# A change to a kernel

A Trainium2 kernel in raw Bass. Each change is traced through the code before it is run; then its result is given, and at the end why.

## The inputs

From the reference program:

~~~python
D_MODEL = 1024
BATCH = 1
SEQ = 1024
DEPTH = 1
DEC_BATCH = 8
DEC_SEQ = 8
PAST_LEN = 4096
PAGE_SIZE = 128
N_HEADS = 8
HEAD_DIM = 64
N_KV_HEADS = 2
GROUP = N_HEADS // N_KV_HEADS
ATTN_DIM = N_HEADS * HEAD_DIM
KV_DIM = N_KV_HEADS * HEAD_DIM
N_IDX_HEADS = 4
IDX_DIM = 64
TOPK_MAX = 256
CONV_DIM = D_MODEL - ATTN_DIM
CONV_WIDTH = 3
MIX_DIM = ATTN_DIM + CONV_DIM
D_FF = 2816
PLE_DIM = 256
ROPE_THETA = 10000.0
RMS_EPS = 1e-6
Q_BLOCK = 128
_SPLITS = (ATTN_DIM, KV_DIM, KV_DIM, N_IDX_HEADS * IDX_DIM, IDX_DIM, N_IDX_HEADS, CONV_DIM, CONV_DIM, CONV_DIM)
PROJ_DIM = ATTN_DIM + 2 * KV_DIM + N_IDX_HEADS * IDX_DIM + IDX_DIM + N_IDX_HEADS + 3 * CONV_DIM
kernel_name = 'hybrid_dsa_shortconv_macaron_step'
_drawn_inputs = setup_inputs
def setup_inputs(seed: int = 0) -> dict:
    key = jax.random.key(seed)
    ks = jax.random.split(key, 32)
    f32 = jnp.float32
    n_pages = PAST_LEN // PAGE_SIZE
    n_pool = (DEC_BATCH * n_pages * 5) // 4
    def nrm(k, shape, scale):
        return jax.random.normal(k, shape, f32) * scale
    def gain(k, shape):
        return 1.0 + 0.05 * jax.random.normal(k, shape, f32)
    page_table = jax.random.permutation(ks[0], n_pool)[:DEC_BATCH * n_pages].reshape(DEC_BATCH, n_pages).astype(jnp.int32)
    return {
        'x_prompt': nrm(ks[1], (BATCH, SEQ, D_MODEL), 1.0),
        'x_sample': nrm(ks[2], (DEC_BATCH, DEC_SEQ, D_MODEL), 1.0),
        'cache_k': nrm(ks[3], (DEPTH, n_pool, PAGE_SIZE, N_KV_HEADS, HEAD_DIM), 1.0),
        'cache_v': nrm(ks[4], (DEPTH, n_pool, PAGE_SIZE, N_KV_HEADS, HEAD_DIM), 1.0),
        'cache_idx_k': nrm(ks[5], (DEPTH, n_pool, PAGE_SIZE, IDX_DIM), 1.0),
        'state_conv': nrm(ks[6], (DEPTH, DEC_BATCH, CONV_WIDTH - 1, CONV_DIM), 1.0),
        'page_table': page_table,
        'p_prompt': nrm(ks[7], (DEPTH, BATCH, SEQ, PLE_DIM), 1.0),
        'p_sample': nrm(ks[8], (DEPTH, DEC_BATCH, DEC_SEQ, PLE_DIM), 1.0),
        'g_ffn1': gain(ks[9], (DEPTH, D_MODEL)),
        'w1_gate': nrm(ks[10], (DEPTH, D_MODEL, D_FF), D_MODEL ** -0.5),
        'w1_up': nrm(ks[11], (DEPTH, D_MODEL, D_FF), D_MODEL ** -0.5),
        'w1_down': nrm(ks[12], (DEPTH, D_FF, D_MODEL), D_FF ** -0.5),
        'g_mix': gain(ks[13], (DEPTH, D_MODEL)),
        'w_in': nrm(ks[14], (DEPTH, D_MODEL, PROJ_DIM), D_MODEL ** -0.5),
        'conv_w': nrm(ks[15], (DEPTH, CONV_WIDTH, CONV_DIM), CONV_WIDTH ** -0.5),
        'w_out': nrm(ks[16], (DEPTH, MIX_DIM, D_MODEL), MIX_DIM ** -0.5),
        'g_ffn2': gain(ks[17], (DEPTH, D_MODEL)),
        'w2_gate': nrm(ks[18], (DEPTH, D_MODEL, D_FF), D_MODEL ** -0.5),
        'w2_up': nrm(ks[19], (DEPTH, D_MODEL, D_FF), D_MODEL ** -0.5),
        'w2_down': nrm(ks[20], (DEPTH, D_FF, D_MODEL), D_FF ** -0.5),
        'g_ple': gain(ks[21], (DEPTH, D_MODEL)),
        'w_ple_gate': nrm(ks[22], (DEPTH, D_MODEL, D_MODEL), D_MODEL ** -0.5),
        'w_ple_proj': nrm(ks[23], (DEPTH, PLE_DIM, D_MODEL), PLE_DIM ** -0.5),
        'g_final': gain(ks[24], (D_MODEL,)),
    }
def setup_inputs(seed=0):
    import zlib
    import numpy as np
    out = dict(_drawn_inputs(seed))
    spreads = {}
    factors = {'g_ffn2': 3.735, 'g_ple': 7.362}
    for name, (base, spread) in spreads.items():
        noise = np.random.default_rng([zlib.crc32(name.encode()), seed]).standard_normal(out[name].shape)
        drawn = base * np.exp(spread * noise) if base else spread * noise
        out[name] = __import__('jax').numpy.asarray(drawn.astype(out[name].dtype))
    for name, factor in factors.items():
        out[name] = (out[name] * factor).astype(out[name].dtype)
    return out
~~~

## The kernel

This version passes the check below. Parts that the changes do not touch are left out, as marked.

~~~python
import numpy as np
import concourse.bass as bass
from concourse import mybir
from contextlib import ExitStack
f32, f32r, bf16, i32 = mybir.dt.float32, mybir.dt.float32r, mybir.dt.bfloat16, mybir.dt.int32
ALU, ACT, AX = mybir.AluOpType, mybir.ActivationFunctionType, mybir.AxisListType
D, FF = 1024, 2816
SEQ, NB, DT = 1024, 8, 8
T = SEQ + NB * DT
KT, FT = D // 128, FF // 128
PAIRS = FT // 2
PAST, PAGE = 4096, 128
PAGES = PAST // PAGE
NPOOL = NB * PAGES * 5 // 4
TOPK = 256
HALF = PAST // 2
HW = HALF + DT
NS = PAST + DT
CH = [(0, 364), (364, 362), (726, 362)]
N_IN, N_OUT, N_PLE = 21, 8, 8
T_K, T_Q, T_V, T_CONV = 3, 4, 8, 9
NEG = -3.0e38
OFF = -float(2 ** 100)
W_READY = 16 + 1
DVE_LO = {4: 1, 7: 4}
POOL_LO = [kt for kt in range(KT) if kt not in DVE_LO.values()]
def ffn_tail():
    for c in range(3):
        for m in range(KT):
            yield "down", c, m
            if c and m == 1:
                yield "sums", c - 1, 0
            if c and m == 2:
                yield "spread", c - 1, 0
            if c and 3 <= m < 7:
                yield "scale", c - 1, 2 * (m - 3)
                yield "scale", c - 1, 2 * (m - 3) + 1
# ... lines 38 to 55 left out
def first_norm():
    for c in range(3):
        for m in range(KT):
            yield "down", c, m
        yield "sums", c, 0
        yield "spread", c, 0
        for kt in range(KT):
            yield "scale", c, kt
def program(nc, x_in, consts_in, ident_in, sel_in, wg_in, ptab_in, rope_in, w_gu, w_d, w_ring, w_pp,
            idx_pages, kv_pages, p_in, y_out, k_out, v_out, ik_out, conv_out, x_spill, idx_flat):
    ctx = ExitStack()
    with ctx:
        def at(name, shape, dt, offset):
            return nc.alloc_sbuf_tensor_at(name, shape, dt, offset=16512 + offset)
        def sem(name):
            return ctx.enter_context(nc.semaphore(name))
# ... lines 72 to 122 left out
        V = at("V", [128, 8, 128], f32, 178688)
# ... lines 124 to 140 left out
        WT = at("WT", [128, 2, 128], f32, 211328)
        kn = at("kn", [128, NB * DT], f32, 212352)
        idxp = [at(f"idxp{s}", [128, 4, 512], f32, 40960 + 8192 * s) for s in range(2)]
        R = [at(f"R{s}", [128, 2, 512], f32, 57344 + 4096 * s) for s in range(2)]
# ... lines 145 to 151 left out
        qbd = at("qbd", [128, NB, 64], f32, 100512)
        vn = at("vn", [DT, NB, 128], f32, 102560)
        dg = at("dg", [128, 2, 128], f32, 5056)
        kT_hi = at("kT_hi", [128, SEQ], f32r, 165632)
        kT_lo = at("kT_lo", [128, SEQ], f32r, 169728)
        qb_hi = [at(f"qb_hi{s}", [128, 4, 128], f32r, 53760 + 2048 * s) for s in range(2)]
        qb_lo = [at(f"qb_lo{s}", [128, 4, 128], f32r, 57856 + 2048 * s) for s in range(2)]
        inv = at("inv", [128, 128], f32, 53248)
        inv_s = at("inv_s", [128, 64], f32, 209664)
        Sx = [at("Sx0", [128, 1024], f32, 205568), at("Sx1", [128, 1024], f32, 40960)]
        PT = [at("PT0", [128, 8, 128], f32, 45056), at("PT1", [128, 8, 128], f32, 49152)]
        Sa = [at(f"Sa{s}", [64, NS], f32, 40960 + 16416 * s) for s in range(2)]
        K_hi = at("K_hi", [128, PAGES, 128], f32r, 73792)
        PTa = [at(f"PTa{s}", [128, 8, 64], f32, 90688 + 2048 * s) for s in range(2)]
        kvr = [at(f"kvr{s}", [128, PAGES, 256], f32r, 110592 + 32768 * s) for s in range(3)]
        qs_hi = at("qs_hi", [128, NB, 64], f32r, 209920)
        qs_lo = at("qs_lo", [128, NB, 64], f32r, 100512)
        kn_hi = at("kn_hi", [128, NB * DT], f32r, 211968)
        kn_lo = at("kn_lo", [128, NB * DT], f32r, 212352)
        kv = [at(f"kv{s}", [128, PAGES, 256], f32, 110592 + 32768 * s) for s in range(3)]
        pe_raw = at("pe_raw", [128, 2, T], f32, 152576)
        pe_hi = at("pe_hi", [128, 2, T], f32r, 135168)
        pe_lo = at("pe_lo", [128, 2, T], f32r, 143872)
        pp_raw = [at(f"pp_raw{s}", [128, 2, 128], f32, 198208 + 1024 * s) for s in range(2)]
        pp_hi = [at(f"pp_hi{s}", [128, 2, 128], f32r, 200256 + 1024 * s) for s in range(2)]
        pp_lo = [at(f"pp_lo{s}", [128, 2, 128], f32r, 202304 + 1024 * s) for s in range(2)]
        y = at("y", [128, KT, T], f32, 40960)
        ps = ctx.enter_context(nc.psum_tensor("ps", [128, 8, 512], f32))
        gain = lambda k, kt: consts[:, k * KT + kt:k * KT + kt + 1]
        tap = lambda j, w: consts[:, 40 + 3 * j + w:41 + 3 * j + w]
        causal8 = consts[64:128, 52:60]
        def block_cols(b):
            o = 128 * (b * (b + 1) // 2)
            return scores[:, o:o + 128 * (b + 1)]
        def halves(u):
            return 1 if u // 8 < 4 else 2
        def logits(u):
            k = halves(u)
            return ps[:, 2 * (u % 2):2 * (u % 2) + k, 0:128 * (u // 8 + 1) // k]
        def bit_unit(j):
            return 1 + 7 * j // 4
        x_loaded = [sem(f"x_loaded{c}") for c in range(3)]
        consts_loaded, sel_loaded, sel_ready, memset_done = sem("consts_loaded"), sem("sel_loaded"), sem("sel_ready"), sem("memset_done")
        sq_done, ssq_done, sums_done, rms_done, recip_done = sem("sq_done"), sem("ssq_done"), sem("sums_done"), sem("rms_done"), sem("recip_done")
        diag_done, spread_done, xnf_done, xn_hi_done = sem("diag_done"), sem("spread_done"), sem("xnf_done"), sem("xn_hi_done")
        xn_pool, xn_dve = sem("xn_pool"), sem("xn_dve")
        F = []
        for f in range(2):
            F.append({n: sem(f"ffn{f}_{n}") for n in (
                "gu_loaded", "d_loaded", "gu_hi_done", "gu_ready", "d_hi_done", "d_ready", "gate_done", "up_done",
                "silu_done", "hmul_done", "h_hi_done", "h_ready", "down_done", "acc_done")})
        idx_gathered, x_spilled, rope_loaded = sem("idx_gathered"), sem("x_spilled"), sem("rope_loaded")
        wi_loaded = [sem(f"wi_loaded{s}") for s in range(2)]
        wi_hi_done, wi_ready, z_done, z_free = sem("wi_hi_done"), sem("wi_ready"), sem("z_done"), sem("z_free")
        iw_out, iw_done, iw_copied = sem("iw_out"), sem("iw_done"), sem("iw_copied")
        rope_step, rope_dve = sem("rope_step"), sem("rope_dve")
        rope_pstep, rope_pool, conv_step, conv_summed, conv_done = sem("rope_pstep"), sem("rope_pool"), sem("conv_step"), sem("conv_summed"), sem("conv_done")
        idx_mm, idx_relu, idx_acc = sem("idx_mm"), sem("idx_relu"), sem("idx_acc")
        prep_zero, prep_dve, wt_done, wm_t, wm_ready = sem("prep_zero"), sem("prep_dve"), sem("wt_done"), sem("wm_t"), sem("wm_ready")
        kn_ready, qbd_zero, qbd_ready, s0_pad = sem("kn_ready"), sem("qbd_zero"), sem("qbd_ready"), sem("s0_pad")
        v_t, v_copied = sem("v_t"), sem("v_copied")
        idx_loaded = [sem(f"idx_loaded{s}") for s in range(2)]
        si_mm, si_relu, si_w, si_evac = sem("si_mm"), sem("si_relu"), sem("si_w"), sem("si_evac")
        top_step, hits_done = sem("top_step"), sem("hits_done")
        qk_done, inv_done, smax_done, nb_done, exp_done, ri_done, dg_done = sem("qk_done"), sem("inv_done"), sem("smax_done"), sem("nb_done"), sem("exp_done"), sem("ri_done"), sem("dg_done")
        tr_done, pt_done, pv_done, o_done = sem("tr_done"), sem("pt_done"), sem("pv_done"), sem("o_done")
        att_hi_done, k_split, q_split, qs_split, K_split = sem("att_hi_done"), sem("k_split"), sem("q_split"), sem("qs_split"), sem("K_split")
        bit_step, bit_ready, thr_step, cand_done, half_counted, s_counted = sem("bit_step"), sem("bit_ready"), sem("thr_step"), sem("cand_done"), sem("half_counted"), sem("s_counted")
        stop_step, smask_ready = sem("stop_step"), sem("smask_ready")
        kv_loaded = [sem(f"kv_loaded{s}") for s in range(3)]
        s_mm, s_evac, s_mx, s_nb, s_exp, s_ri, s_norm = sem("s_mm"), sem("s_evac"), sem("s_mx"), sem("s_nb"), sem("s_exp"), sem("s_ri"), sem("s_norm")
        s_tr, s_pt, s_pvg, s_pv, s_inv, s_o = sem("s_tr"), sem("s_pt"), sem("s_pvg"), sem("s_pv"), sem("s_inv"), sem("s_o")
        x_back, mix_hi, mixa_ready, mixc_ready, wo_added = [sem(f"x_back{j}") for j in range(4)], sem("mix_hi"), sem("mixa_ready"), sem("mixc_ready"), sem("wo_added")
        pe_loaded, pe_hi_done, pe_ready = sem("pe_loaded"), sem("pe_hi_done"), sem("pe_ready")
        pp_loaded = [sem(f"pp_loaded{s}") for s in range(2)]
        pp_hi_done, pp_ready = sem("pp_hi_done"), sem("pp_ready")
        pg_done, pj_done, sig_done, pmul_done, ple_done = sem("pg_done"), sem("pj_done"), sem("sig_done"), sem("pmul_done"), sem("ple_done")
        stored = sem("stored")
        y_stored = sem("y_stored")
        def wait(eng, s, v):
            if v > 0:
                eng.wait_ge(s, v)
        def x_final(eng, k, c, m):
            if k == 0:
                eng.wait_ge(x_loaded[c], 16)
            elif k in (1, 3):
                eng.wait_ge(F[k // 2]["acc_done"], 2 + 24 * (PAIRS - 1) + 8 * c + m + 1)
            elif k == 2:
                eng.wait_ge(wo_added, 3 * m + c + 1)
            else:
                eng.wait_ge(ple_done, 3 * m + c + 1)
        def steps_to(k, c, m, tiles):
            return 3 * tiles * k + (3 * m + c + 1 if k in (2, 4) else tiles * c + m + 1)
        def add_square(eng, k, c, m):
            if m == 0:
                return
            o, n = CH[c]
            done = steps_to(k, c, m - 1, KT - 1)
            eng.wait_ge(sq_done, steps_to(k, c, m, KT))
            wait(eng, ssq_done, done - 1)
            eng.tensor_tensor(ssq[:, o:o + n], (sq[k][0] if m == 1 else ssq)[:, o:o + n], sq[k][m][:, o:o + n], ALU.add).then_inc(ssq_done, 1)
        def normed(eng, k, c):
            eng.wait_ge(xn_pool, len(POOL_LO) * (3 * k + c + 1))
            eng.wait_ge(xn_dve, len(DVE_LO) * (3 * k + c + 1))
        block = ctx.enter_context(nc.Block())
        @block.sync
        def _(sp):
# ... lines 259 to 263 left out
            def page_numbers(first, n=8):
                return nc.values_load_multi_w_load_instructions(ptab[0:1, bass.ds(first, n)], engines=(mybir.EngineType.SP,),
                                                                min_val=0, max_val=NPOOL - 1)[1]
            def gather(i, j):
                for r, page in enumerate(page_numbers(i * PAGES + j)):
                    sp.dma_start(idx_flat[bass.ds(i, 1), :, bass.ds(j * PAGE + r * PAGE, PAGE)],
                                 idx_pages[bass.ds(page, 1)]).then_inc(idx_gathered, 16)
            def ffn_loads(f, i, beside):
                with sp.Fori(0, 2) as s:
                    sp.wait_ge(F[f]["gu_ready"], i * 2 + s + 1)
                    sp.dma_start(raw_gu[:, :, :, :], w_gu[f][bass.ds(i * 2 + s, 1)].rearrange("o p a k n -> p (o a) k n")).then_inc(F[f]["gu_loaded"], 16)
                    if beside:
                        gather(i, s * 8)
                with sp.Fori(0, 2) as s:
                    sp.wait_ge(F[f]["d_ready"], i * 2 + s + 1)
                    sp.dma_start(raw_d[:, :], w_d[f][bass.ds(i * 2 + s, 1)].rearrange("o p n -> p (o n)")).then_inc(F[f]["d_loaded"], 16)
                    if beside:
                        gather(i, s * 8 + 16)
            sp.wait_ge(consts_loaded, 16 * 5)
# ... lines 283 to 286 left out
            def ring_load(w):
                wait(sp, wi_ready, w - 1)
                sp.dma_start(wraw[w % 2][:, :, :], w_ring[w]).then_inc(wi_loaded[w % 2], 16)
# ... lines 290 to 307 left out
            def idx_load(kc):
                wait(sp, si_mm, 2 * (kc - 1))
                sp.dma_start(idxp[kc % 2][:, :, :],
                             idx_flat[:, :, kc * 512:kc * 512 + 512].rearrange("(pr b) d k -> (b d) pr k", b=2)).then_inc(idx_loaded[kc % 2], 16)
            for kc in range(8):
                idx_load(kc)
            def kv_load(b):
                with sp.Fori(0, PAGES // 16) as j:
                    for r, page in enumerate(page_numbers(j * 16 + b * PAGES, 16)):
                        sp.dma_start(kv[b % 3][:, bass.ds(j * 16 + r, 1), :], kv_pages[bass.ds(page, 1)].rearrange("o p n -> p o n")).then_inc(kv_loaded[b % 3], 16)
# ... lines 318 to 358 left out
        def _(pool):
# ... lines 360 to 362 left out
            def norm(k, order):
                for what, c, m in order:
                    o, n = CH[c]
                    if what == "down" and k and m in (2, 4, 6):
                        add_square(nc.gpsimd, k, c, m)
                    elif what == "scale" and m in POOL_LO and k < 4:
                        pool.wait_ge(xn_hi_done, KT * (3 * k + c) + m + 1)
                        nc.gpsimd.tensor_tensor(xn_lo[:, m, o:o + n], sq[k][m][:, o:o + n], xn_hi[:, m, o:o + n].bitcast(f32), ALU.subtract).then_inc(xn_pool, 1)
# ... lines 371 to 374 left out
                def split_gu(i, s):
                    pool.wait_ge(s_["gu_loaded"], i * 32 + 16 * (s + 1))
                    pool.wait_ge(s_["up_done"], i * 6 + (3 * s + 1))
                    nc.gpsimd.tensor_tensor(gu_hi[s][:, :, :, :], raw_gu[:, :, :, :], zero[:, :].unsqueeze(2).unsqueeze(3).to_broadcast([128, 2, KT, 128]), ALU.add).then_inc(s_["gu_hi_done"], 1)
                    pool.wait_ge(s_["gu_hi_done"], i * 2 + (s + 1))
                    nc.gpsimd.tensor_tensor(gu_lo[s][:, :, :, :], raw_gu[:, :, :, :], gu_hi[s][:, :, :, :].bitcast(f32), ALU.subtract).then_inc(s_["gu_ready"], 1)
                def split_d(i):
                    pool.wait_ge(s_["down_done"], i * 24 + W_READY)
                    for s in range(2):
                        pool.wait_ge(s_["d_loaded"], i * 32 + 16 * (s + 1))
                        nc.gpsimd.tensor_tensor(d_hi[:, s, :], raw_d[:, :], zero[:, :].to_broadcast([128, D]), ALU.add).then_inc(s_["d_hi_done"], 1)
                        pool.wait_ge(s_["d_hi_done"], i * 2 + (s + 1))
                        nc.gpsimd.tensor_tensor(d_lo[:, s, :], raw_d[:, :], d_hi[:, s, :].bitcast(f32), ALU.subtract).then_inc(s_["d_ready"], 1)
# ... lines 388 to 398 left out
            def ring_lo(w):
                pool.wait_ge(wi_hi_done, w + 1)
                nc.gpsimd.tensor_tensor(wi_lo[w % 2][:, :, :], wraw[w % 2][:, :, :], wi_hi[w % 2][:, :, :].bitcast(f32), ALU.subtract).then_inc(wi_ready, 1)
# ... lines 402 to 407 left out
            def step(ins, s, count):
                count[0] += 1
                ins.then_inc(s, 1)
                pool.wait_ge(s, count[0])
            rsteps, csteps = [0], [0]
            g = nc.gpsimd
            for t in range(T_K, N_IN):
                if t + 2 < N_IN:
                    ring_lo(t + 2)
                if t in range(T_K, T_V):
# ... lines 418 to 425 left out
                    if t == T_K:
                        pool.wait_ge(rope_pool, 1)
                        g.tensor_copy(kn[:, :], kT[:, SEQ:T]).then_inc(kn_ready, 1)
                if t >= T_CONV and (t - T_CONV) % 3 == 1:
                    j = (t - T_CONV) // 3
                    u, a, yb, cb = tb[0], tb[1], tb[3], tb[2]
# ... lines 432 to 445 left out
                    pool.drain().then_inc(conv_summed, 1)
                if t >= T_CONV and (t - T_CONV) % 3 == 2:
                    pool.wait_ge(z_free, 3 * t + 3)
                    g.tensor_tensor(convf[:, j, :], yb[:, :], cb[:, :], ALU.mult).then_inc(conv_done, 1)
            pool.wait_ge(z_done, 3 * N_IN)
            g.memset(S0[0:64, HALF:HW], NEG).then_inc(s0_pad, 1)
            g.memset(qbd[:, :, :], 0.0).then_inc(qbd_zero, 1)
            pool.wait_ge(qbd_zero, 1)
            pool.wait_ge(rope_pool, 5)
            for gg in range(4):
                for n in range(2):
                    last = g.tensor_copy(qbd[64 * n:64 * n + 64, :, 32 * n + 8 * gg:32 * n + 8 * gg + 8],
                                         qT[64 * n:64 * n + 64, gg, SEQ:T].rearrange("p (b t) -> p b t", t=DT))
            last.then_inc(qbd_ready, 1)
            pool.wait_ge(qbd_ready, 1)
            def split(hi, lo, raw, zeros, done):
                g.tensor_tensor(hi, raw, zeros, ALU.add).then_inc(att_hi_done, 1)
                att_parts[0] += 1
                pool.wait_ge(att_hi_done, att_parts[0])
                return g.tensor_tensor(lo, raw, hi.bitcast(f32), ALU.subtract).then_inc(done, 1)
            att_parts = [0]
            bit_steps = [0]
            sb = lambda ins: step(ins, bit_step, bit_steps)
            def sample_bit(j):
                pool.wait_ge(s_counted, j + 1)
                sb(g.tensor_tensor(s_other[:, :], s_reached[:, :], s_other[:, :], ALU.add))
                if j == 0:
                    sb(g.tensor_scalar(s_thr[:, :], s_other[:, :], TOPK - 0.5, -1.0, ALU.is_lt, ALU.mult))
                else:
                    sb(g.tensor_scalar(s_keep[:, :], s_other[:, :], TOPK - 0.5, s_bit_f[:, :], ALU.is_ge, ALU.mult))
                sb(g.tensor_scalar(s_bit_f[:, :], s_bit_f[:, :], 0.5, None, ALU.mult))
                g.tensor_copy(s_bit_i[:, :], s_bit_f[:, :]).then_inc(bit_ready, 1)
            pool.wait_ge(prep_dve, 1)
            split(kT_hi[:, :], kT_lo[:, :], kT[:, 0:SEQ], zero[:, :].to_broadcast([128, SEQ]), k_split)
            pool.wait_ge(si_w, 9)
            g.memset(s_bit_f[:, :], float(2 ** 31))
            g.memset(s_cand[:, :].bitcast(f32), 0.0).then_inc(bit_ready, 1)
            def split_q(b):
                wait(pool, qk_done, 8 * (b - 1))
                split(qb_hi[b % 2][:, :, :], qb_lo[b % 2][:, :, :], qT[:, :, 128 * b:128 * b + 128],
                      zero[:, :].unsqueeze(2).to_broadcast([128, 4, 128]), q_split)
            for j in range(32):
                for b in range(1, 8):
                    if 8 * (b - 1) < bit_unit(j) and (j == 0 or 8 * (b - 1) >= bit_unit(j - 1)):
                        split_q(b)
                sample_bit(j)
            split(qs_hi[:, :, :], qs_lo[:, :, :], qbd[:, :, :], zero[:, :].unsqueeze(2).to_broadcast([128, NB, 64]), qs_split)
            split(kn_hi[:, :], kn_lo[:, :], kn[:, :], zero[:, :].to_broadcast([128, NB * DT]), qs_split)
            pool.wait_ge(smask_ready, 1)
            for b in range(NB):
                pool.wait_ge(kv_loaded[b % 3], 16 * PAGES * (b // 3 + 1))
                for gr in range(4):
                    if b:
                        pool.wait_ge(s_mm, 9 * (b - 1) + 2 * gr + 2)
                    split(K_hi[:, 8 * gr:8 * gr + 8, :], kvr[b % 3][:, 8 * gr:8 * gr + 8, 0:128], kv[b % 3][:, 8 * gr:8 * gr + 8, 0:128],
                          zero[:, :].unsqueeze(2).to_broadcast([128, 8, 128]), K_split)
            ring_lo(N_IN)
            for c, (o, n) in enumerate(CH):
                pool.wait_ge(mix_hi, 2 * c + 1)
                g.tensor_tensor(xn_lo[:, 4:8, o:o + n], convf[:, :, o:o + n], xn_hi[:, 4:8, o:o + n].bitcast(f32), ALU.subtract).then_inc(mixc_ready, 1)
            ring_lo(N_IN + 1)
            for w in range(N_IN + 2, N_IN + N_OUT):
                ring_lo(w)
            ffn(1)
            ring_lo(N_IN + N_OUT)
            norm(3, ffn_tail())
            pool.wait_ge(pe_hi_done, 1)
            g.tensor_tensor(pe_lo[:, :, :], pe_raw[:, :, :], pe_hi[:, :, :].bitcast(f32), ALU.subtract).then_inc(pe_ready, 1)
            for m in range(N_PLE):
                if m:
                    ring_lo(N_IN + N_OUT + m)
                pool.wait_ge(pp_hi_done, m + 1)
                g.tensor_tensor(pp_lo[m % 2][:, :, :], pp_raw[m % 2][:, :, :], pp_hi[m % 2][:, :, :].bitcast(f32), ALU.subtract).then_inc(pp_ready, 1)
        @block.scalar
        def _(act):
            A = nc.scalar.activation
            act.wait_ge(memset_done, 1)
            act.wait_ge(sel_loaded, 16)
            A(sel[:, :, :].rearrange("p (a b) m -> p a (b m)", a=2), hf[:, 0:2, 0:256], ACT.Copy).then_inc(sel_ready, 1)
            def square(k, c, m):
                o, n = CH[c]
                x_final(act, k, c, m)
                A(sq[k][m][:, o:o + n], x[:, m, o:o + n], ACT.Square).then_inc(sq_done, 1)
            def norm(k, order, step_square):
                for what, c, m in order:
                    o, n = CH[c]
                    if what == step_square:
                        square(k, c, KT - 1 if k in (2, 4) else m)
                    elif what == "sums":
                        act.wait_ge(sums_done, 3 * k + c + 1)
                        A(rstd[:, c % 2, 0, :], ps[:, c, 0:3], ACT.Sqrt, bias=eps[:, :], scale=1.0 / D).then_inc(rms_done, 1)
                    elif what == "scale" and k < 4:
                        act.wait_ge(xnf_done, KT * (3 * k + c) + m + 1)
                        A(xn_hi[:, m, o:o + n], sq[k][m][:, o:o + n], ACT.Copy).then_inc(xn_hi_done, 1)
# ... lines 540 to 552 left out
            def ring_hi(w):
                act.wait_ge(wi_loaded[w % 2], 16 * (w // 2 + 1))
                if w in (0, N_IN + N_OUT):
                    act.wait_ge(F[w // N_IN]["up_done"], 4 + 6 * PAIRS)
                elif w < N_IN + N_OUT:
                    wait(act, z_done, 3 * (w - 1))
                else:
                    wait(act, pg_done, 3 * (w - 1 - N_IN - N_OUT))
                A(wi_hi[w % 2][:, :, :], wraw[w % 2][:, :, :], ACT.Copy).then_inc(wi_hi_done, 1)
            def evac(t):
                for c, (o, n) in enumerate(CH):
# ... lines 564 to 587 left out
                    else:
                        j, part = divmod(t - T_CONV, 3)
                        if c == 0 and part == 0:
                            act.wait_ge(rope_pool, 5)
                        if c == 0:
# ... lines 593 to 639 left out
            G = 0
            def pt_evac(u, G):
                nblk = u // 8 + 1
                for o in range(0, nblk, 4):
                    k = min(4, nblk - o)
                    act.wait_ge(tr_done, G + 1)
                    if o == 0:
                        wait(act, pv_done, u - 1)
                    A(PT[u % 2][:, o:o + k, :].rearrange("p a b -> p (a b)"), ps[:, 4 + G % 2, 0:128 * k], ACT.Copy).then_inc(pt_done, 1)
                    G += 1
                return G
            for u in range(65):
                if u < 64:
# ... lines 653 to 656 left out
                if u >= 1:
                    G = pt_evac(u - 1, G)
# ... lines 659 to 694 left out
            def ple_hi(m):
                if m:
                    ring_hi(N_IN + N_OUT + m)
                act.wait_ge(pp_loaded[m % 2], 16 * (m // 2 + 1))
                wait(act, pj_done, 3 * (m - 1))
                A(pp_hi[m % 2][:, :, :], pp_raw[m % 2][:, :, :], ACT.Copy).then_inc(pp_hi_done, 1)
# ... lines 701 to 703 left out
            def sigmoid(m, c):
                o, n = CH[c]
                act.wait_ge(pg_done, 3 * m + c + 1)
                wait(act, pmul_done, 3 * (m - 1) + c + 1)
                A(silu[:, c, 0:n], ps[:, c, 0:n], ACT.Sigmoid).then_inc(sig_done, 1)
# ... lines 709 to 720 left out
        def _(dve):
            v = nc.vector
            dve.wait_ge(consts_loaded, 16 * 5)
            def norm(k, order, add):
                for what, c, m in order:
# ... lines 726 to 744 left out
                    elif what == "scale":
                        dve.wait_ge(spread_done, 3 * k + c + 1)
                        out = sq[k][m][:, o:o + n] if k < 4 else y[:, m, o:o + n]
                        v.scalar_tensor_tensor(out=out, in0=x[:, m, o:o + n], scalar=gain(k, m),
                                               in1=ps[:, 3 + c, 0:n], op0=ALU.mult, op1=ALU.mult).then_inc(xnf_done, 1)
                        if k < 4 and m in DVE_LO:
                            kt = DVE_LO[m]
                            dve.wait_ge(xn_hi_done, KT * (3 * k + c) + kt + 1)
# ... lines 753 to 756 left out
                def h_parts(i):
                    for s in range(2):
                        for c, (o, n) in enumerate(CH):
                            u = i * 6 + (3 * s + c)
                            dve.wait_ge(s_["silu_done"], u + 1)
                            dve.wait_ge(s_["up_done"], u + 5)
                            v.tensor_tensor(hf[:, c, 0:n], silu[:, c, 0:n], ps[:, 3 + c, 0:n], ALU.mult).then_inc(s_["hmul_done"], 1)
                            dve.wait_ge(s_["h_hi_done"], u + 1)
                            v.tensor_tensor(h_lo[:, s, o:o + n], hf[:, c, 0:n], h_hi[:, s, o:o + n].bitcast(f32), ALU.subtract).then_inc(s_["h_ready"], 1)
                def add(i, c, m):
                    o, n = CH[c]
                    dve.wait_ge(s_["down_done"], i * 24 + (W_READY + 8 * c + m + 1))
                    v.scalar_tensor_tensor(out=x[:, m, o:o + n], in0=ps[:, 6 + m % 2, 0:n], scalar=0.5,
                                           in1=x[:, m, o:o + n], op0=ALU.mult, op1=ALU.add).then_inc(s_["acc_done"], 1)
# ... lines 771 to 778 left out
            def step(ins, s):
                count[id(s)] = count.get(id(s), 0) + 1
                ins.then_inc(s, 1)
                dve.wait_ge(s, count[id(s)])
# ... lines 783 to 840 left out
            def reach(cand_f, op, out):
                for b in range(2, 8):
                    last = v.tensor_scalar(hit[b - 2][:, :], block_cols(b), cand_f[:, b - 2:b - 1], None, op, ALU.add,
                                           accum_out=out[:, b - 2:b - 1])
                return last
            v.memset(bit_f[:, :], float(2 ** 31))
            v.memset(cand[:, :].bitcast(f32), 0.0)
# ... lines 848 to 890 left out
            def o_evac(k):
                dve.wait_ge(pv_done, 2 * k + 2)
                b, g_ = divmod(k, 4)
                wait(dve, o_done, k)
                v.tensor_copy(inv[:, :], ps[:, 6 + k % 2, 128:256]).then_inc(inv_done, 1)
                dve.wait_ge(inv_done, k + 1)
                v.tensor_tensor(attn[:, g_, 128 * b:128 * b + 128], ps[:, 6 + k % 2, 0:128], inv[:, :], ALU.mult).then_inc(o_done, 1)
# ... lines 898 to 900 left out
            dve.wait_ge(conv_done, 4)
            st = lambda ins: step(ins, stop_step)
            def sample_count(j):
                dve.wait_ge(bit_ready, j + 1)
                if j >= 2:
                    v.tensor_tensor(s_thr[:, :], s_thr[:, :], s_keep[:, :], ALU.bitwise_xor).then_inc(thr_step, 1)
                    dve.wait_ge(thr_step, j - 1)
                if j >= 1:
                    v.tensor_tensor(s_cand[:, :], s_thr[:, :], s_bit_i[:, :], ALU.bitwise_xor).then_inc(cand_done, 1)
                    dve.wait_ge(cand_done, j)
                v.tensor_scalar(eqb[:, :], S0[:, :], s_cand[:, :].bitcast(f32), None, ALU.is_ge, ALU.add, accum_out=s_reached[:, :]).then_inc(half_counted, 1)
                dve.wait_ge(half_counted, j + 1)
                v.tensor_copy(s_other[0:64, :], s_reached[64:128, :])
                v.tensor_copy(s_other[64:128, :], s_reached[0:64, :]).then_inc(s_counted, 1)
            tau = s_thr[:, :].bitcast(f32)
            def sample_ties():
                dve.wait_ge(bit_ready, 33)
                st(v.tensor_tensor(s_thr[:, :], s_thr[:, :], s_keep[:, :], ALU.bitwise_xor))
                st(v.tensor_scalar(Wk[:, :], S0[:, :], tau, None, ALU.is_gt, ALU.add, accum_out=cnt[:, 0:1]))
                st(v.tensor_scalar(eqb[:, :], S0[:, :], tau, None, ALU.is_equal, ALU.add, accum_out=cnt[:, 1:2]))
            def sample_room():
                v.tensor_copy(cnt[0:64, 2:3], cnt[64:128, 0:1])
                v.tensor_copy(cnt[64:128, 2:3], cnt[0:64, 0:1])
                v.memset(cnt[0:64, 3:4], 0.0)
                st(v.tensor_copy(cnt[64:128, 3:4], cnt[0:64, 1:2]))
                st(v.tensor_tensor(cnt[:, 4:5], cnt[:, 0:1], cnt[:, 2:3], ALU.add))
                st(v.tensor_tensor(cnt[:, 4:5], cnt[:, 4:5], cnt[:, 3:4], ALU.add))
                st(v.tensor_scalar(cnt[:, 5:6], cnt[:, 4:5], -1.0, float(TOPK), ALU.mult, ALU.add))
                st(v.tensor_tensor_scan(cum[:, :], eqb[:, :], eqb[:, :], 0.0, ALU.add, ALU.max))
            def sample_mask():
                st(v.scalar_tensor_tensor(out=cum[:, :], in0=cum[:, :], scalar=cnt[:, 5:6], in1=eqb[:, :], op0=ALU.is_le, op1=ALU.mult))
                st(v.tensor_tensor(Wk[:, :], Wk[:, :], cum[:, :], ALU.add))
                v.tensor_scalar(smask[:, :], Wk[:, :], -1.0, -OFF, ALU.add, ALU.mult).then_inc(smask_ready, 1)
            def inverse(u):
                dve.wait_ge(exp_done, u + 1)
                v.reciprocal(ri[:, u % 2:u % 2 + 1], rs[:, u % 2:u % 2 + 1]).then_inc(ri_done, 1)
                dve.wait_ge(ri_done, u + 1)
                wait(dve, pv_done, u - 1)
                v.tensor_scalar(dg[:, u % 2, :], ident[:, 0, :], ri[:, u % 2:u % 2 + 1], None, ALU.mult).then_inc(dg_done, 1)
            beside = {bit_unit(j): (lambda j=j: sample_count(j)) for j in range(32)}
            beside.update({57: sample_ties, 59: sample_room, 61: sample_mask})
            for u in range(64):
                n = 128 * (u // 8 + 1)
                s = u % 2
                dve.wait_ge(qk_done, u + 1)
                if u >= 2:
                    dve.wait_ge(tr_done, groups[u - 1])
                v.tensor_tensor_reduce(out=Sx[s][:, 0:n].rearrange("p (a b) -> p a b", a=halves(u)), in0=logits(u),
                                       in1=block_cols(u // 8).rearrange("p (a b) -> p a b", a=halves(u)),
                                       scale=1.0, scalar=NEG, op0=ALU.add, op1=ALU.max, accum_out=mx[:, s:s + 1]).then_inc(smax_done, 1)
                dve.wait_ge(smax_done, u + 1)
                v.tensor_scalar(nb[:, s:s + 1], mx[:, s:s + 1], -0.125, None, ALU.mult).then_inc(nb_done, 1)
                if u >= 1:
                    inverse(u - 1)
                if u >= 3 and u % 2 == 1:
                    o_evac((u - 3) // 2)
                if u in beside:
                    beside[u]()
            inverse(63)
            o_evac(31)
            def s_out(b):
                dve.wait_ge(s_pv, b + 1)
                wait(dve, s_o, b)
                v.tensor_copy(inv_s[:, :], ps[:, 6 + b % 2, 64:128]).then_inc(s_inv, 1)
                dve.wait_ge(s_inv, b + 1)
                for n in range(2):
                    last = v.tensor_tensor(attn[64 * n:64 * n + 64, :, SEQ + 8 * b:SEQ + 8 * b + 8],
                                           ps[64 * n:64 * n + 64, 6 + b % 2, 32 * n:32 * n + 32].rearrange("p (g t) -> p g t", t=DT),
                                           inv_s[64 * n:64 * n + 64, 32 * n:32 * n + 32].rearrange("p (g t) -> p g t", t=DT), ALU.mult)
                last.then_inc(s_o, 1)
            def s_inverse(b):
                s = b % 2
                dve.wait_ge(s_exp, b + 1)
                v.reciprocal(ri[0:64, s:s + 1], rs[0:64, s:s + 1]).then_inc(s_ri, 1)
                dve.wait_ge(s_ri, b + 1)
                v.tensor_scalar(dg[0:64, s, 0:64], ident[0:64, 0, 0:64], ri[0:64, s:s + 1], None, ALU.mult).then_inc(s_norm, 1)
            dve.wait_ge(smask_ready, 1)
            for b in range(NB):
                s = b % 2
                for kc in range(9):
                    q = 9 * b + kc
                    n = 512 if kc < 8 else DT
                    dve.wait_ge(s_mm, q + 1)
                    if kc == 5 and b >= 1:
                        s_inverse(b - 1)
                    if kc == 0 and b >= 2:
                        dve.wait_ge(s_tr, 5 * (b - 1))
                    v.tensor_scalar(Sa[s][:, 512 * kc:512 * kc + n], ps[0:64, q % 4, 0:n], 1.0, None, ALU.mult, ALU.max,
# ... lines 989 to 1000 left out
            def residual(m, c):
                o, n = CH[c]
                w = N_IN + m
                dve.wait_ge(x_back[m // 2], 16)
                dve.wait_ge(z_done, 3 * w + c + 1)
                v.tensor_tensor(x[:, m, o:o + n], ps[:, (3 * w + c) % 6, 0:n], x[:, m, o:o + n], ALU.add).then_inc(wo_added, 1)
# ... lines 1007 to 1016 left out
            def embed(m, c):
                o, n = CH[c]
                q = 3 * m + c
                dve.wait_ge(sig_done, q + 1)
                dve.wait_ge(pj_done, q + 1)
                v.tensor_tensor(hf[:, c, 0:n], silu[:, c, 0:n], ps[:, 3 + c, 0:n], ALU.mult).then_inc(pmul_done, 1)
                dve.wait_ge(pmul_done, q + 1)
                v.tensor_tensor(x[:, m, o:o + n], x[:, m, o:o + n], hf[:, c, 0:n], ALU.add).then_inc(ple_done, 1)
# ... lines 1025 to 1033 left out
        def _(pe):
            mm = nc.tensor.matmul
            def split_mm(out, hi, lo, mhi, mlo, first, last):
                mm(out, hi, mhi, start=first, stop=False)
                mm(out, hi, mlo, start=False, stop=False)
                return mm(out, lo, mhi, start=False, stop=last)
            def norm(k, order, part):
                for what, c, m in order:
# ... lines 1042 to 1049 left out
                    elif what == "spread":
# ... lines 1051 to 1053 left out
                        last.then_inc(spread_done, 1)
                    elif what != "scale" and part:
                        part(what, c, m)
            def ffn(f, between):
                s_ = F[f]
                def product(i, s, c, a, kts):
                    o, n = CH[c]
                    if a == 0 and kts[0] == 0:
                        pe.wait_ge(s_["gu_ready"], i * 2 + (s + 2))
                        pe.wait_ge(s_["hmul_done"], i * 6 + (3 * s + c + 1))
                    for kt in kts:
                        last = split_mm(ps[:, 3 * a + c, 0:n], gu_hi[s][:, a, kt, :], gu_lo[s][:, a, kt, :],
                                        xn_hi[:, kt, o:o + n], xn_lo[:, kt, o:o + n], kt == 0, kt == KT - 1)
                    if kts[-1] == KT - 1:
                        last.then_inc(s_["up_done"] if a else s_["gate_done"], 1)
                def gate_up(i, s, c):
                    for a in range(2):
                        product(i, s, c, a, range(KT))
                def down(i, c, m):
                    o, n = CH[c]
                    if m == 0:
                        pe.wait_ge(s_["h_ready"], i * 6 + (3 + c + 1))
                    pe.wait_ge(s_["acc_done"], i * 24 + (8 * c + m + 1))
                    for s in range(2):
                        last = split_mm(ps[:, 6 + m % 2, 0:n], d_hi[:, s, 128 * m:128 * m + 128], d_lo[:, s, 128 * m:128 * m + 128],
                                        h_hi[:, s, o:o + n], h_lo[:, s, o:o + n], s == 0, s == 1)
                    last.then_inc(s_["down_done"], 1)
                def gate_up_pair(i, done=(), first=False):
                    for s in range(2):
                        for c in range(3):
                            if s or c not in done:
                                if first:
                                    normed(pe, 2 * f, c)
                                gate_up(i, s, c)
                    pe.wait_ge(s_["d_ready"], i * 2 + 3)
# ... lines 1089 to 1107 left out
            def ring_tile(par, bank0, ready, free):
                ready()
                for c, (o, n) in enumerate(CH):
                    free(c)
                    for kt in range(KT):
                        last = split_mm(ps[:, (bank0 + c) % 6, 0:n], wi_hi[par][:, kt, :], wi_lo[par][:, kt, :],
                                        xn_hi[:, kt, o:o + n], xn_lo[:, kt, o:o + n], kt == 0, kt == KT - 1)
                    last.then_inc(z_done, 1)
            pe.wait_ge(memset_done, 1)
            def ffn_free(f):
                pe.drain().then_inc(F[f]["down_done"], W_READY)
                pe.drain().then_inc(F[f]["up_done"], 4)
# ... lines 1120 to 1123 left out
                def free(c, t=t):
                    if t == 0:
                        normed(pe, 1, c)
                    wait(pe, z_free, 3 * t + c - 5)
# ... lines 1128 to 1171 left out
            def si_logits(kc):
                n = 512 if kc < 8 else DT
                if kc < 8:
                    pe.wait_ge(idx_loaded[kc % 2], 16 * (kc // 2 + 1))
                for gr in range(2):
                    wait(pe, si_relu, 2 * (kc - 2) + gr + 1)
                    for pr in range(2):
                        rhs = idxp[kc % 2][:, 2 * gr + pr, :] if kc < 8 else ikn[:, 2 * gr + pr, :]
                        last = mm(ps[64 * pr:64 * pr + 64, 2 * (kc % 2) + gr, 0:n], iqbd[:, 2 * gr + pr, :], rhs, start=True, stop=True)
                    last.then_inc(si_mm, 1)
# ... lines 1182 to 1210 left out
            G = 0
            qk(0)
            def transpose_probs(u, G):
                b = u // 8
                pe.wait_ge(exp_done, u + 1)
                for o in range(0, b + 1, 4):
                    wait(pe, pt_done, G - 1)
                    for j in range(o, min(o + 4, b + 1)):
                        last = nc.tensor.transpose(ps[:, 4 + G % 2, 128 * (j - o):128 * (j - o) + 128], Sx[u % 2][:, 128 * j:128 * j + 128], ident[:, 0, :])
                    last.then_inc(tr_done, 1)
                    G += 1
                return G
            def pv(u, G):
                b, r = divmod(u, 8)
                g_, n_ = divmod(r, 2)
                pe.wait_ge(pt_done, G)
                wait(pe, o_done, u // 2 - 1)
                for j in range(b + 1):
                    last = mm(ps[64 * n_:64 * n_ + 64, 6 + (u // 2) % 2, 0:128], V[:, j, 64 * n_:64 * n_ + 64], PT[u % 2][:, j, :],
                              start=j == 0, stop=j == b)
                pe.wait_ge(dg_done, u + 1)
                mm(ps[64 * n_:64 * n_ + 64, 6 + (u // 2) % 2, 128:256], ones[:, 0:64], dg[:, u % 2, :], start=True, stop=True).then_inc(pv_done, 1)
            for u in range(65):
# ... lines 1234 to 1237 left out
                if u < 64:
                    G = transpose_probs(u, G)
# ... lines 1240 to 1256 left out
            def transpose_group(b, gr):
                k = 5 * b + gr
                wait(pe, s_pt, k - 1)
                for j in range(8) if gr < 4 else (0,):
                    o, n = 128 * (8 * gr + j), 128 if gr < 4 else DT
                    last = nc.tensor.transpose(ps[0:n, 4 + k % 2, 64 * j:64 * j + 64], Sa[b % 2][:, o:o + n], ident[0:64, 0, 0:64])
                last.then_inc(s_tr, 1)
            def pv_group(b, gr):
                pe.wait_ge(s_pt, 5 * b + gr + 1)
                for j in range(8 * gr, 8 * gr + 8):
                    last = mm(ps[:, 6 + b % 2, 0:64], kv[b % 3][:, j, 128:256], PTa[(5 * b + gr) % 2][:, j - 8 * gr, :], start=j == 0, stop=False)
                last.then_inc(s_pvg, 1)
# ... lines 1269 to 1292 left out
            def free(c, m):
                if m == 0:
                    pe.wait_ge(mixa_ready, c + 1)
                    pe.wait_ge(mixc_ready, c + 1)
                wait(pe, wo_added, 3 * m + c - 5)
# ... lines 1298 to 1300 left out
            def tile_part(bank, par, what, c):
                o, n = CH[c]
                for kt in range(0, KT // 2) if what == "head" else range(KT // 2, KT):
                    last = split_mm(ps[:, bank, 0:n], wi_hi[par][:, kt, :], wi_lo[par][:, kt, :],
                                    xn_hi[:, kt, o:o + n], xn_lo[:, kt, o:o + n], kt == 0, kt == KT - 1)
                return last
            w_last = N_IN + N_OUT - 1
            pe.wait_ge(wi_ready, w_last + 1)
            def wo_part(what, c, m):
                if what == "head":
                    free(c, N_OUT - 1)
                last = tile_part((3 * w_last + c) % 6, w_last % 2, what, c)
                if what == "rest":
                    last.then_inc(z_done, 1)
            norm(2, list(tile_tail())[:-(KT + 2)], wo_part)
            ffn(1, [(0, 2)])
            def proj(m, c):
                o, n = CH[c]
                for kt in range(2):
                    last = split_mm(ps[:, 3 + c, 0:n], pp_hi[m % 2][:, kt, :], pp_lo[m % 2][:, kt, :],
                                    pe_hi[:, kt, o:o + n], pe_lo[:, kt, o:o + n], kt == 0, kt == 1)
                last.then_inc(pj_done, 1)
            def gate(m, what, c):
                w = N_IN + N_OUT + m
                if what == "head":
                    if m == 0:
                        normed(pe, 3, c)
                    wait(pe, pmul_done, 3 * (m - 1) + c + 1)
                last = tile_part(c, w % 2, what, c)
                if what == "rest":
                    last.then_inc(pg_done, 1)
# ... lines 1332 to 1342 left out
            def last_part(what, c, m):
                gate(N_PLE - 1, what, c)
                if what == "rest":
                    proj(N_PLE - 1, c)
            norm(4, tile_tail(), last_part)
def kernel(**inputs):
# ... lines 1349 to 1352 left out
    def tokens(prompt, sample, width):
        both = np.concatenate([prompt.reshape(-1, width), sample.reshape(-1, width)])
        return np.ascontiguousarray(both.reshape(T, width // 128, 128).transpose(2, 1, 0))
    def tiles(w):
        return w.reshape(w.shape[0] // 128, 128, -1, 128).transpose(2, 1, 0, 3)
    q0, k0, v0, iq0, ik0, iw0, cb0, cc0, ch0, end = np.cumsum([0, 512, 128, 128, 256, 64, 4, 512, 512, 512])
    head = lambda o, h: list(range(o + 64 * h, o + 64 * h + 64))
# ... lines 1360 to 1383 left out
    pos = np.concatenate([np.arange(SEQ), np.tile(PAST + np.arange(DT), NB)]).astype(np.float32)
# ... lines 1385 to 1402 left out
    t = {k: nc.dram_tensor("in_" + k, a.shape, mybir.dt.from_np(a.dtype), kind="ExternalInput").ap() for k, a in arrays.items()}
    outs = {"y": (128, KT, T), "k": (128, T), "v": (128, T), "ik": (64, T), "conv": (128, 4, 18)}
    o = {k: nc.dram_tensor("out_" + k, s, f32, kind="ExternalOutput").ap() for k, s in outs.items()}
    x_spill = nc.dram_tensor("x_spill", (128, KT, T), f32, kind="Internal").ap()
    idx_flat = nc.dram_tensor("idx_flat", (NB, 64, PAST), f32, kind="Internal").ap()
# ... lines 1408 to 1415 left out
    cs = conv[:, :, 2:18].reshape(128, 4, NB, 2).transpose(2, 3, 1, 0).reshape(1, NB, 2, 512)
    return (y[:SEQ].reshape(1, SEQ, D), y[SEQ:].reshape(NB, DT, D),
            k[:SEQ].reshape(1, 1, SEQ, 2, 64), v[:SEQ].reshape(1, 1, SEQ, 2, 64), ik[:SEQ].reshape(1, 1, SEQ, 64), cp,
            k[SEQ:].reshape(1, NB, DT, 2, 64), v[SEQ:].reshape(1, NB, DT, 2, 64), ik[SEQ:].reshape(1, NB, DT, 64), cs)
~~~

## The check

Each version is built for the chip and then run in the instruction-level simulator with its race detector on. The run must end, and the outputs must be finite and agree with the reference within bounds. A version can fail by a data race, a semaphore race, a deadlock, NaN or inf, wrong values, a read of memory that it has not written, or a refusal by the build. The simulator fills memory that was never written with NaN and refuses most reads of bytes that still belong to an earlier tile.

## Change 1, to the kernel above

~~~diff
--- before.py
+++ after.py
@@ -189,7 +189,7 @@
             k = halves(u)
             return ps[:, 2 * (u % 2):2 * (u % 2) + k, 0:128 * (u // 8 + 1) // k]
         def bit_unit(j):
-            return 1 + 7 * j // 4
+            return 1 + 3 * j // 2
         x_loaded = [sem(f"x_loaded{c}") for c in range(3)]
         consts_loaded, sel_loaded, sel_ready, memset_done = sem("consts_loaded"), sem("sel_loaded"), sem("sel_ready"), sem("memset_done")
         sq_done, ssq_done, sums_done, rms_done, recip_done = sem("sq_done"), sem("ssq_done"), sem("sums_done"), sem("rms_done"), sem("recip_done")
@@ -938,7 +938,7 @@
                 wait(dve, pv_done, u - 1)
                 v.tensor_scalar(dg[:, u % 2, :], ident[:, 0, :], ri[:, u % 2:u % 2 + 1], None, ALU.mult).then_inc(dg_done, 1)
             beside = {bit_unit(j): (lambda j=j: sample_count(j)) for j in range(32)}
-            beside.update({57: sample_ties, 59: sample_room, 61: sample_mask})
+            beside.update({50: sample_ties, 53: sample_room, 56: sample_mask})
             for u in range(64):
                 n = 128 * (u // 8 + 1)
                 s = u % 2
~~~

### Trace

1. The diff, hunk by hunk.
   - Hunk 1: `bit_unit(j)` becomes `1 + 3 * j // 2`. It is read by DVE's `beside` table and by the Pool loop that places `split_q(b)`. It touches `q_split`, `att_hi_done`, `qb_hi`/`qb_lo`, `bit_ready` and `s_counted`.
   - Hunk 2: `sample_ties`, `sample_room` and `sample_mask` move from units 57, 59, 61 to 50, 53, 56. They touch `s_thr`, `Wk`, `eqb`, `cum`, `cnt`, `smask`, `stop_step` and `smask_ready`.

2. Values of the new function. j = 0 gives 1, j = 1 gives 2, j = 2 gives 4, j = 3 gives 5, j = 16 gives 25, j = 26 gives 40, j = 27 gives 41, j = 30 gives 46, j = 31 gives 1 + 93 // 2 = 47. The old function ended at 1 + 217 // 4 = 55.
   Do two counts share a unit, so that one dictionary key overwrites another? Steps alternate 1 and 2, so all 32 keys differ, and 50, 53, 56 lie above 47. No count is lost and their order is kept.

3. The handshake of the counts. DVE's `sample_count(j)` waits `bit_ready` at j + 1; Pool's memset gives the first increment and `sample_bit(j - 1)` the rest. `sample_bit(j)` waits `s_counted` at j + 1, given by `sample_count(j)`.
   - j = 0: `bit_ready` 1 and `s_counted` 1, at unit 1.
   - j = 16: `bit_ready` 17 needs `sample_bit(15)`, which follows unit 23.
   - j = 31: `bit_ready` 32, at unit 47; `sample_bit(31)` then raises it to 33.
   `sample_ties` at unit 50 waits `bit_ready` 33, which can arrive, since unit 47 precedes unit 50 on DVE. No circle appears in this pair alone.

4. The Pool loop uses the same function: `if 8 * (b - 1) < bit_unit(j) and (j == 0 or 8 * (b - 1) >= bit_unit(j - 1)): split_q(b)`. It picks, for each b, the first j whose unit exceeds 8(b - 1). Worked by hand:
   - b = 1: 0 < 1, at j = 0.
   - b = 2: 8 lies between `bit_unit(4)` = 7 and `bit_unit(5)` = 8; 8 < 8 fails. At j = 6 the unit is 10, and 8 >= 8 holds, so it is placed there.
   - b = 6: 40 < 41 at j = 27, and 40 >= `bit_unit(26)` = 40 holds.
   - b = 7: 48 < `bit_unit(j)` is required, yet the largest value is 47. The condition is false for every j.
   Formerly 55 exceeded 48, so block 7 was placed.

5. Is `split_q(7)` issued anywhere else? The Pool code from `def split` to its end is printed in full. After the loop come `split(qs_hi...)`, `split(kn_hi...)`, then `pool.wait_ge(smask_ready, 1)`. `qs_hi` and `kn_hi` increment `qs_split`, not `q_split`. So `q_split` receives six increments, for b = 1 to 6, where the earlier kernel gave seven.
   `att_parts` is counted at issue, so the Pool's own `att_hi_done` waits stay consistent and Pool is not stuck there.

6. Who needs the seventh? Units 56 to 63 are block 7, as `block_cols(u // 8)` and `n = 128 * (u // 8 + 1)` show. Their queries go to `qb_hi[1]`/`qb_lo[1]`, which last received block 5. The PE body of `qk` is left out, so the wait there is not visible. `q_split` is a fresh semaphore whose purpose is to order Pool's writes before the matmul reads; a per-block count would need the seventh increment at unit 56. The Trainium skill says engines synchronise only through semaphores, so such a wait is needed for correctness of every block that Pool splits.

7. Following that wait. PE stops before the matmuls of unit 56, and `qk_done` stays at 56. DVE at u = 56 executes `dve.wait_ge(qk_done, u + 1)`, that is 57, and stops. `sample_mask`, now at u = 56, comes after that wait, so `smask_ready` is never raised. Pool then stops at `pool.wait_ge(smask_ready, 1)`. Every waiter depends on an increment that no instruction issues. Without the wait, block 7 would multiply stale block 5 queries and give wrong values.

8. Hunk 2's remaining question: do the moved mask steps break order among themselves? They keep the order ties, room, mask on DVE, with `st` waiting after most steps, and 50 < 53 < 56. The printed waiters on `smask_ready` are Pool and DVE, and no printed line reads `smask`. The addresses of `Wk`, `eqb` and `cum` are left out, so an overlap at the earlier units cannot be excluded, but nothing printed shows one.

9. Weighing. The certain fact is that block 7's query split vanishes, because 48 < 47 never holds. The first consequence expected is PE waiting for ever on `q_split` at unit 56, with DVE and Pool behind it. Wrong values from stale `qb_hi[1]` is the lesser alternative, if the unseen `qk` counts otherwise. The forecast is a hang.

Verdict before the run: it deadlocks (chance of passing: 2 in 100).

### Result

The version deadlocked.

~~~text
DeadlockException: Deadlock detected!
simulate(): machine quiescent with 19 timeline(s) still parked — deadlock:
  The program has branches, so an instruction said to be still to come may never run.
  Core 0: PE is stuck at I-12864 (Matmult, kernel.py:1037): q_split (Sem200) is 6 and must be >= 7. Everything found on this core that adds to it has run; PL I-4378 (TensorTensor, kernel.py:465) is the last in program order.
  Core 0: DVE is stuck at I-8344 (EventSemaphore, just before kernel.py:948): qk_done (Sem187) is 56 and must be >= 57. PE I-12869 (Matmult, kern
~~~

## Trying a fix

Steps 4, 5 and 7 found it: `q_split` is 6 of 7, and DVE's `qk_done` 56 of 57 follows; the message is cut there. A repair can issue `split_q(7)` outside the `bit_unit(j)` test; after the loop keeps both new schedules.

~~~diff
--- before.py
+++ after.py
@@ -490,4 +490,7 @@
                         split_q(b)
                 sample_bit(j)
+            for b in range(1, 8):
+                if 8 * (b - 1) >= bit_unit(31):
+                    split_q(b)
             split(qs_hi[:, :, :], qs_lo[:, :, :], qbd[:, :, :], zero[:, :].unsqueeze(2).to_broadcast([128, NB, 64]), qs_split)
             split(kn_hi[:, :], kn_lo[:, :], kn[:, :], zero[:, :].to_broadcast([128, NB * DT]), qs_split)
~~~

The added loop picks only b = 7, since 48 >= 47. Its `qk_done` wait for 48 is met once unit 47 is reached, before unit 56 needs the split, so `q_split` reaches 7 without a circle. Pool counts `att_hi_done` at issue, so its own waits stay right. The remaining risk is storage: `Wk`, `cum` and `smask` are written earlier than before, and their left-out addresses might overlap block 6 scores. A pass remains likelier. Chance of passing: 76 in 100.

The patched version passed the check.

The run confirms that the patch cures the fault in the simulator: each of blocks 1 to 7 gets its split from Pool once, and both moved schedules stay. It was not run on a chip. The overlap the forecast feared for `Wk`, `cum` and `smask`, a guess at left-out addresses, did not show. The patch gives up only the interleaving of block 7's split with the counts: it now follows `sample_bit(31)`. Hunk 2 depends on hunk 1: with the old `bit_unit`, keys 50 and 53 would replace the counts of j = 28 and j = 30, and `sample_ties` at unit 50 would wait for a `bit_ready` of 33 that needs the count at unit 55.

## Why change 1 failed

The Pool loop places block b only at a `j` where `8 * (b - 1) < bit_unit(j)`, so the last value of `bit_unit` must exceed 48 for block 7 to be placed. Before the change `bit_unit(31)` = 1 + 217 // 4 = 55 gave that. PE's wait line is left out, but the message shows it. A chip would hang as well: the Trainium skill's page on debugging hangs lists unsatisfiable semaphore waits as a cause (not run).

The trace in hindsight. The forecast was right. Step 4 decided it, by testing the largest new `bit_unit` against the threshold of block 7; step 5's count of the increments holds too. Step 6 rested on the left-out body of `qk`, and said so; the result settles that PE does wait for a seventh `q_split`. Step 7's alternative of stale block 5 queries therefore does not occur. Step 8's doubt over the addresses of `Wk`, `eqb` and `cum` at the moved units is not settled by this deadlock; the patched version shows no fault there in the simulator.

To carry over. When a schedule function is compressed, find every other loop that uses its values as thresholds, and check that its largest value still passes the last threshold, or that the code after the loop issues what is left over, so that each unit of work is issued once.
